# A change to a kernel

A Trainium2 kernel in raw Bass. Each change is traced through the code before it is run; then its result is given, and at the end why.

## The inputs

From the reference program:

~~~python
D_MODEL = 1024
BATCH = 1
SEQ = 256
DEPTH = 2
CTX_LEN = 256
GRID_W = 64
MLA_HEADS = 8
QK_NOPE_DIM = 64
QK_ROPE_DIM = 32
QK_HEAD_DIM = QK_NOPE_DIM + QK_ROPE_DIM
V_HEAD_DIM = 64
Q_LORA_RANK = 256
KV_LORA_RANK = 128
MLA_OUT = MLA_HEADS * V_HEAD_DIM
CONV_DIM = 512
CONV_K = 3
IN_SPLITS = [Q_LORA_RANK,
             Q_LORA_RANK + KV_LORA_RANK,
             Q_LORA_RANK + KV_LORA_RANK + QK_ROPE_DIM,
             Q_LORA_RANK + KV_LORA_RANK + QK_ROPE_DIM + CONV_DIM,
             Q_LORA_RANK + KV_LORA_RANK + QK_ROPE_DIM + 2 * CONV_DIM]
D_IN = Q_LORA_RANK + KV_LORA_RANK + QK_ROPE_DIM + 3 * CONV_DIM
KV_COL_START = Q_LORA_RANK
KV_COL_END = Q_LORA_RANK + KV_LORA_RANK + QK_ROPE_DIM
MIX_WIDTH = MLA_OUT + CONV_DIM
D_FF = 2816
N_MOD = 9
ROPE_BASE = 10000.0
EPS = 1e-6
Q_BLOCK = 128
ATTN_SCALE = 1.0 / math.sqrt(QK_HEAD_DIM)
HEAD_DIM = 64
ROPE_THETA = 10000.0
NEG_INF = -1e30
NA_HEADS = 8
NA_WIN_H = 8
NA_WIN_W = 16
DIFF_HEADS = 4
SWA_BLOCK = 128
def setup_inputs(seed=0):
    out = dict(first_inputs(seed))
    for name, value in second_inputs(seed + 1).items():
        if name != "x":
            out[name + "_2"] = value
    return out
def setup_inputs(seed=0):
    import zlib
    import numpy as np
    out = dict(_drawn_inputs(seed))
    spreads = {}
    factors = {'ctx': 3.274,
     'b_ada': 2.979,
     'q_norm_w': 8.0,
     'kv_norm_w': 8.0,
     'norm1_g_2': 5.319,
     'norm2_g_2': 4.097,
     'na_rpb_2': 8.0,
     'diff_lambda_2': 4.436,
     'diff_subln_g_2': 4.998,
     'swa_sink_2': 8.0}
    for name, (base, spread) in spreads.items():
        noise = np.random.default_rng([zlib.crc32(name.encode()), seed]).standard_normal(out[name].shape)
        drawn = base * np.exp(spread * noise) if base else spread * noise
        out[name] = __import__('jax').numpy.asarray(drawn.astype(out[name].dtype))
    for name, factor in factors.items():
        out[name] = (out[name] * factor).astype(out[name].dtype)
    return out
~~~

## The kernel

This version passes the check below. Parts that the changes do not touch are left out, as marked.

~~~python
from contextlib import ExitStack
import concourse.bass as bass
import numpy as np
from concourse import mybir
F32 = mybir.dt.float32
U32 = mybir.dt.uint32
ALU = mybir.AluOpType
ACT = mybir.ActivationFunctionType
AX = mybir.AxisListType.X
P = 128
D = 1024
KC = D // P
TL, TC = 256, 256
T = TL + TC
LAT, CTX = slice(0, TL), slice(TL, T)
EPS = 1e-6
FF = 2816
FC = FF // P
FH = FC // 2
HEADS = 8
QK, NOPE, ROPE, VD = 96, 64, 32, 64
QRANK, KVRANK = 256, 128
# ... lines 23 to 28 stand in the diff
DIFF_H = 4
SWA_Q, SWA_KV, WINDOW = 16, 4, 128
PH, NKEYS, TOPK = 8, 128, 16
HP = 2 * PH
LAM_INIT = 0.2
NEG = -1e30
LOWEST = -3.4028234663852886e38
SLOTS = 8
UNIT = 2048
BANKS = 8
WORK = 22016
def param_layout():
    sizes = dict(
        norm_w=2 * 3 * KC, b_ada=2 * MOD1 * KC, b_mod=2 * MOD2 * KC, cond1=KC * 2, cond2=KC * 2,
        q_norm=2 * 2, kv_norm=2, conv_w=2 * 3 * CC, final1=KC, norm1=2 * KC, norm2=2 * KC, final2=KC,
        lam=4 * HD, subln=1, sink=SWA_Q, bias=NA_H * 6 * GRID,
        cos1=TL, sin1=TL, cos2=TL, sin2=TL, near=GRID, band=2 * TL, ident=P, iota=P)
    at, out = 0, {}
    for name, n in sizes.items():
        out[name] = (at, n)
# ... lines 49 to 57 stand in the diff
        out += ffn(l, 2)
    peer = lambda l: [(f"peer_q_{l}", 8, UNIT), (f"peer_keys_{l}", 1, UNIT), (f"experts_{l}", P, UNIT)]
    out += [("even_in", 12, UNIT), ("even_v", 4, UNIT), ("even_out", 4, UNIT)] + peer(0)
    out += [("odd_in", 10, UNIT), ("odd_v", 1, UNIT), ("odd_out", 4, UNIT)] + peer(1)
    return out
# ... lines 63 to 66 left out
class Plan:
    def __init__(self):
        self.panel0, self.unit0, self.loads = {}, {}, []
        self.panels = self.units = 0
        sizes = {name: (n, w) for name, n, w in streams()}
        def stage(name, panels, *uses):
            self.panel0[name] = self.panels
            for stream, last in uses:
                n, w = sizes[stream]
                assert len(last) == n, (stream, n, len(last))
                self.unit0[stream] = self.units
# ... lines 78 to 93 stand in the diff
                          (f"ukv_{l}", [46]), (f"out_{l}", out4(47)))
        stage("final1", 1)
        for l, name in ((0, "even"), (1, "odd")):
            nt = (T if l == 0 else TL) // P
            stage(f"{name}_norm", 1)
# ... lines 99 to 108 left out
class Steps:
    def __init__(self, eng, sem):
        self.eng, self.sem, self.n = eng, sem, 0
    def count(self, ins):
        ins.then_inc(self.sem, 1)
        self.n += 1
    def wait(self):
        self.eng.wait_ge(self.sem, self.n)
# ... lines 117 to 119 left out
def wait_for(eng, sem, value):
    if value > 0:
        eng.wait_ge(sem, value)
def spread(ap, axis, n):
    ap = ap.unsqueeze(axis)
    return ap.to_broadcast([n if i == axis else s for i, s in enumerate(ap.shape)])
def build(nc, d, out_dram, stop=None):
    plan = Plan()
    lay, n_params = param_layout()
    with ExitStack() as ctx:
        sb = lambda name, shape: ctx.enter_context(nc.sbuf_tensor(name, shape, F32))
        sem = lambda name: ctx.enter_context(nc.semaphore(name))
        ring = sb("weight_ring", [P, SLOTS, UNIT])
        x = sb("x", [P, KC, T])
        h = sb("h", [P, KC, T])
# ... lines 135 to 142 stand in the diff
        ones = sb("ones", [P, P])
        eps = sb("eps", [P, 1])
        small = sb("small", [P, 64])
        ps = [ctx.enter_context(nc.psum_tensor(f"bank{b}", [P, 512], F32)) for b in range(BANKS)]
        gates_dram = nc.dram_tensor("gates", [P, P, T], F32, kind="Internal").ap()
        def param(name, **dims):
            at, n = lay[name]
            v = params[:, at:at + n]
            if dims:
                names = list(dims)
                v = v.rearrange(f"p ({' '.join(names)}) -> p {' '.join(names)}", **dims)
            return v
        def scratch():
            at = [0]
            def take(*shape):
                n = int(np.prod(shape))
                v = work[:, at[0]:at[0] + n]
                at[0] += n
                assert at[0] <= WORK, at[0]
                if len(shape) > 1:
                    names = "abcd"[:len(shape)]
                    v = v.rearrange(f"p ({' '.join(names)}) -> p {' '.join(names)}", **dict(zip(names, shape)))
                return v
            return take
        tile_picks = param("bias")[:, 0:3 * P].rearrange("p (a t) -> p a t", a=3)
        ident, iota = param("ident"), param("iota")
        neg_lam, lam_tmp, sub_gain = small[:, 0:1], small[:, 1:8], small[:, 8:9]
        row_max, neg_max, row_sum, row_inv = (small[:, 16 + 4 * i:20 + 4 * i] for i in range(4))
        routed = work[:, WORK - 3 * T:].rearrange("p (a t) -> p a t", a=3)
        ones_ready, lam_sums, lam_exps = sem("ones_ready"), sem("lam_sums"), sem("lam_exps")
        params_loaded, x_loaded, ctx2_loaded = sem("params_loaded"), sem("x_loaded"), sem("ctx2_loaded")
        slot_full = [sem(f"slot_full{s}") for s in range(SLOTS)]
# ... lines 175 to 181 stand in the diff
        lora_ready, conv_input, conv_ready = sem("lora_ready"), sem("conv_input"), sem("conv_ready")
        scores_done, max_ready, exp_done = sem("scores_done"), sem("max_ready"), sem("exp_done")
        probs_ready, probs_turned, turned_copied = sem("probs_ready"), sem("probs_turned"), sem("turned_copied")
        outs_done, out_copied = sem("outs_done"), sem("out_copied")
        keys_scored, picks_ready = sem("keys_scored"), sem("picks_ready")
        softmax_in, softmax_out, routed_copied = sem("softmax_in"), sem("softmax_out"), sem("routed_copied")
        first_ready, second_ready = sem("first_ready"), sem("second_ready")
        second_begun, tile_ready, gates_done, gates_copied = sem("second_begun"), sem("tile_ready"), sem("gates_done"), sem("gates_copied")
        gates_stored = [sem(f"gates_stored{b}") for b in range(2)]
        gates_loaded = [sem(f"gates_loaded{b}") for b in range(2)]
        hidden_done, gelu_ready, hidden_ready, acc_added = (
            sem("hidden_done"), sem("gelu_ready"), sem("hidden_ready"), sem("acc_added"))
        result_ready, out_stored = sem("result_ready"), sem("out_stored")
# ... lines 195 to 205 stand in the diff
            stages.append(("norm", f"norm1_{l}", dict(t=T, gain=gain1[:, l, 0], shift=m1(0))))
            stages.append(("ffn", f"ffn1_{l}", dict(t=T, n=1, l=l, gate=gate1[:, l, 0])))
            stages.append(("norm", f"norm2_{l}", dict(t=T, gain=gain1[:, l, 1], shift=m1(3))))
# ... lines 209 to 214 stand in the diff
            last = TL if l == 1 else T
            stages.append(("norm", f"{name}_norm", dict(t=T, gain=gain2[:, l, 0], shift=m2(0))))
            stages.append((name, name, dict(t=last, gate=m2(2))))
            stages.append(("norm", f"peer_norm_{l}", dict(t=last, gain=gain2[:, l, 1], shift=m2(3))))
            stages.append(("peer", f"peer_{l}", dict(t=last, l=l, gate=m2(5))))
        stages.append(("final", "final2", dict(gain=param("final2"))))
        if stop is not None:
            stages = stages[:stop]
# ... lines 223 to 229 stand in the diff
        shared_at = 4 * 520 + 2 * 4 * TL + 4 * TL
        mla_q, mla_k = take(HEADS, T), take(HEADS, T)
        mla_v = take(4, CONV)
        mla_gb = take(CC, T)
        mla_u = take(CC, T)
# ... lines 235 to 242 left out
        take = after_shared()
# ... lines 244 to 248 left out
        take = after_shared()
        sw_q, sw_k, sw_v = take(8, TL), take(2, T), take(4, 256)
        biased_odd = take(4, 520)
        take = scratch()
# ... lines 253 to 261 left out
        take = scratch()
# ... lines 263 to 265 left out
        take = scratch()
# ... lines 267 to 273 left out
        def job(q, k, nk, v, dv, row, dst, scale, prep=None, width=None, first=True, last=True, lam=False):
# ... lines 275 to 312 left out
        for kind, name, s in stages:
            if kind == "mix":
                job_lists[name] = mla_jobs(s["t"])
            elif kind == "even":
                job_lists[name] = even_jobs()
            elif kind == "odd":
                job_lists[name] = odd_jobs()
        at = {}
# ... lines 321 to 334 stand in the diff
                counts["lora"] += 2
                counts["conv"] += 1
                counts["free"] += 47
            if kind == "even":
                counts["square"] += 4
# ... lines 340 to 358 left out
        def _(sp):
            sp.dma_start(params[:], d["params"]).then_inc(params_loaded, 16)
# ... lines 361 to 363 left out
            names = [name for _, name, _ in stages]
            for name, stream, n, w, last in plan.loads:
                if name not in names:
                    break
                u0 = len(freed)
# ... lines 369 to 375 stand in the diff
                    load(u, (u0 + u) % SLOTS, d[stream][u])
                if whole > 1:
                    step = last[SLOTS] - last[0]
                    assert all(last[u + SLOTS] - last[u] == step for u in range((whole - 1) * SLOTS))
                    with sp.Fori(0, whole - 1) as i:
                        for j in range(SLOTS):
                            sp.wait_ge(panel_done, i * step + last[j])
                            load(j, (u0 + j) % SLOTS,
                                 d[stream][bass.ds(i * SLOTS + (SLOTS + j), 1)].rearrange("a p n -> p (a n)"))
                for u in range(SLOTS * whole, n):
                    sp.wait_ge(panel_done, freed[u0 + u - SLOTS])
# ... lines 387 to 389 left out
            else:
                sp.wait_ge(passed["dve"], len(stages))
            sp.dma_start(out_dram, h[:, :, LAT]).then_inc(out_stored, 16)
            sp.wait_ge(out_stored, 16)
        def barrier(eng, me, k):
            eng.drain().then_inc(passed[me], 1)
# ... lines 396 to 401 stand in the diff
            def full(u, more=0):
                pe.wait_ge(slot_full[u % SLOTS], more * 16 + 16 * (u // SLOTS + 1))
            def block_of(u, j, width=P):
                return ring[:, u % SLOTS, j * width:(j + 1) * width]
            def panel(bank, u, j0, src, cols, n=KC):
# ... lines 407 to 434 stand in the diff
                    i = mm(ps[bank][:, 0:cols], ones[:], src, start=k == 0, stop=k == len(srcs) - 1)
                i.then_inc(panel_done, 1)
            def norm_stage(name, s):
                t = s.get("t", TL)
                sum_squares(0, [h[:, kc, 0:t] for kc in range(KC)], t, at[name]["square"])
# ... lines 440 to 456 stand in the diff
                    for j in range(4):
                        pe.wait_ge(ffn_added, i * 4 + (o0 + j + 1))
                        for half in range(2):
                            u = u0 + 2 * j + half
                            full(u, i)
                            for k in range(FH):
                                kc = half * FH + k
                                o = mm(ps[j][:, 0:t], block_of(u, k), ffn_hidden[:, kc, 0:t], start=kc == 0, stop=kc == FC - 1)
                        o.then_inc(panel_done, 1)
            def out_product(name, stream, t, first):
                u0 = plan.unit0[stream]
# ... lines 468 to 472 left out
            def attention(name):
                jobs, m0, n0 = job_lists[name], at[name]["tile"], at[name]["job"]
                o0 = at[name]["out"]
                def scores(n):
                    for t in range(2):
# ... lines 478 to 480 left out
                        mm(ps[m % 4][:, 0:j["nk"]], j["q"][t], j["k"], start=True, stop=True).then_inc(scores_done, 1)
# ... lines 482 to 509 left out
            def projections(name, u0, specs, f0, p=0):
                seen = -1
                for u, j0, n, src, cols in specs:
                    pe.wait_ge(bank_free, f0 + p - 3)
# ... lines 514 to 519 left out
            def value_rows(u0, units, width, f0, p):
                pe.wait_ge(bank_free, f0 + p)
                per = UNIT // width
                for kc in range(KC):
# ... lines 524 to 526 left out
                    for tt in range(4):
                        i = mm(ps[(p + tt) % BANKS][:, 0:width], h[:, kc, tt * P:tt * P + P], block_of(u, kc % per, width),
                               start=kc == 0, stop=kc == KC - 1)
                        if kc == KC - 1:
                            i.then_inc(panel_done, 1)
                return p + 4
            def mix_stage(name, s):
                l, t, f0, q0 = s["l"], s["t"], at[name]["free"], at[name]["square"]
                u0 = plan.unit0[f"in_{l}"]
                p = projections(name, u0, [(0, 0, KC, h, t), (0, KC, KC, h, t), (1, 0, KC, h, T), (1, KC, KC, h, T),
                                           (2, 0, KC, h, T)] + [(3 + c // 2, (c % 2) * KC, KC, h, t) for c in range(CC)], f0)
                pe.wait_ge(bank_free, f0 + p - 3)
                sum_squares(p % BANKS, [mla_sq[:, c, 0:t] for c in range(2)], t, q0)
                pe.wait_ge(bank_free, f0 + p - 2)
# ... lines 541 to 547 left out
                for hd in range(HEADS):
                    pe.wait_ge(bank_free, f0 + p - 3)
                    mm(ps[p % BANKS][0:NOPE, :], ring[:, u % SLOTS, hd * NOPE:(hd + 1) * NOPE], mla_ckv,
                       start=True, stop=True).then_inc(panel_done, 1)
                    p += 1
                for tt in range(4):
                    pe.wait_ge(bank_free, f0 + p - 3)
                    mm(ps[p % BANKS][:, 0:CONV], mla_ckv[:, tt * P:tt * P + P], ring[:, u % SLOTS, CONV:2 * CONV],
                       start=True, stop=True).then_inc(panel_done, 1)
                    p += 1
                pe.wait_ge(bank_free, f0 + p + 4 - 4)
# ... lines 559 to 562 left out
            def even_stage(name, s):
                f0 = at[name]["free"]
                u0 = plan.unit0["even_in"]
# ... lines 566 to 570 left out
                pe.wait_ge(bank_free, f0 + p)
# ... lines 572 to 576 left out
            def odd_stage(name, s):
                f0 = at[name]["free"]
# ... lines 579 to 582 left out
                pe.wait_ge(bank_free, f0 + p)
# ... lines 584 to 586 left out
            def peer_stage(name, s):
                l, t, f0 = s["l"], s["t"], at[name]["free"]
                nt, t0 = t // P, at[name]["ptile"]
                projections(name, plan.unit0[f"peer_q_{l}"], [(c // 2, (c % 2) * KC, KC, h, t) for c in range(HP)], f0)
                pe.wait_ge(bank_free, f0 + 16)
                u = plan.unit0[f"peer_keys_{l}"]
                full(u)
                def key_scores(tt):
                    if tt:
                        pe.wait_ge(keys_scored, 4 * (t0 + tt))
                    for b in range(4):
# ... lines 598 to 600 left out
                        i.then_inc(panel_done, 1)
                key_scores(0)
                for tt in range(nt):
# ... lines 604 to 610 left out
                    i.then_inc(panel_done, 1)
# ... lines 612 to 624 left out
                u0 = plan.unit0[f"experts_{l}"]
# ... lines 626 to 632 left out
                def down(g, n):
                    pe.wait_ge(hidden_ready, n * GROUP + (h0 + 4 + GROUP))
                    for dc in range(KC):
                        pe.wait_ge(acc_added, n * KC + (a0 + dc + 1))
# ... lines 637 to 639 left out
                        o.then_inc(panel_done, 1)
                rounds = P // SLOTS
# ... lines 642 to 649 left out
                        up(0, i + 1, i * SLOTS + SLOTS)
                    down(1, i * 2 + 1)
                with pe.Fori(0, rounds - 1) as i:
                    one_round(i, False)
# ... lines 654 to 660 stand in the diff
                barrier(pe, "pe", i)
        @block.scalar
        def _(act):
            A = nc.scalar.activation
            def norm_stage(name, s):
# ... lines 666 to 668 left out
                for kc in range(KC):
                    A(h[:, kc, 0:t], x[:, kc, 0:t], ACT.Square).then_inc(squares_ready, 1)
                act.wait_ge(panel_done, plan.panel0[name] + 1)
                A(work[:, 0:t], ps[0][:, 0:t], ACT.Sqrt, bias=eps[:, 0:1], scale=1.0 / D).then_inc(root_ready, 1)
                if "shift" in s:
                    for kc in range(KC):
                        act.wait_ge(scaled_ready, at[name]["scaled"] + kc + 1)
                        for half in range(t // TL):
                            c = slice(half * TL, half * TL + TL)
                            A(h[:, kc, c], h[:, kc, c], ACT.Identity, bias=s["shift"][:, kc, half:half + 1],
                              scale=s["gain"][:, kc, half:half + 1])
                if name == "final1":
                    act.wait_ge(ctx2_loaded, 16)
# ... lines 682 to 694 stand in the diff
                def exps(n):
                    j = jobs[n]
                    src = biased_odd if name == "odd" else biased
                    for t in range(2):
# ... lines 699 to 718 left out
            def root(name, k, dst, panel, bank, cols, width):
                act.wait_ge(panel_done, plan.panel0[name] + panel + 1)
                A(dst, ps[bank][:, 0:cols], ACT.Sqrt, bias=eps[:, 0:1], scale=1.0 / width).then_inc(root_ready, 1)
            def mix_stage(name, s):
                t, f0 = s["t"], at[name]["free"]
                for c, (src, cols, p) in enumerate(((mla_cq[:, 0], t, 0), (mla_cq[:, 1], t, 1), (mla_ckv, T, 2))):
                    act.wait_ge(bank_free, f0 + p + 1)
                    A(mla_sq[:, c, 0:cols], src[:, 0:cols], ACT.Square).then_inc(squares_ready, 1)
# ... lines 727 to 729 left out
            def even_stage(name, s):
# ... lines 731 to 733 left out
                for hd in range(DIFF_H):
                    A(sub_sq[:, hd, :], h[:, 4 + hd, :], ACT.Square).then_inc(squares_ready, 1)
# ... lines 736 to 739 left out
            def peer_stage(name, s):
                t, t0, p0 = s["t"], at[name]["ptile"], plan.panel0[name]
                nt = t // P
                for tt in range(nt):
                    if tt:
                        act.wait_ge(picks_ready, t0 + tt)
                    for b in range(4):
                        act.wait_ge(panel_done, p0 + 16 + keys_panel(tt) + b + 1)
                        A(sc[:, 4 * b:4 * b + 4, :].rearrange("p a b -> p (a b)"), ps[b][:, :], ACT.Copy).then_inc(keys_scored, 1)
                    act.wait_ge(softmax_in, t0 + tt + 1)
                    A(soft, soft, ACT.Exp).then_inc(softmax_out, 1)
                    act.wait_ge(panel_done, p0 + 16 + picks_panel(tt, nt) + 1)
# ... lines 752 to 754 left out
                with act.Fori(0, nt) as i:
                    for half in range(2):
                        act.wait_ge(gates_stored[half], i * 16 + 16 * (t0 + 1))
# ... lines 758 to 762 left out
                        act.wait_ge(gates_copied, i * 32 + (8 + g0 + 16 * half + 16))
                        act.dma_start(gates_dram[:, :, bass.ds(i * P + half * 64, 64)].rearrange("f s t -> s f t"),
                                      gate_tile[:, half]).then_inc(gates_stored[half], 16)
                for half in range(2):
                    act.wait_ge(gates_stored[half], 16 * (t0 + nt + 1))
                h0 = at[name]["peer"] * P
                with act.Fori(0, P // 4) as i:
                    for j in range(4):
                        act.wait_ge(hidden_done, i * 4 + (h0 + j + 1))
                        act.wait_ge(hidden_ready, i * 4 + (h0 + j + 1))
                        A(gelu_out[:, j, 0:t], ps[j][:, 0:t], ACT.Gelu).then_inc(gelu_ready, 1)
            act.wait_ge(params_loaded, 16)
            for k in range(2):
                A(cond[:, k], param(f"cond{k + 1}", a=KC, b=2), ACT.Silu).then_inc(cond_ready, 1)
# ... lines 777 to 785 stand in the diff
                barrier(act, "act", i)
        @block.vector
        def _(dve):
# ... lines 789 to 815 stand in the diff
                                               spread(param(w, l=2, c=KC)[:, l], 2, 2), ALU.add, ALU.mult)
                dve.wait_ge(lam_exps, 1)
                link(V.tensor_tensor(lam_tmp[:, 4:5], lam_tmp[:, 3:4], lam_tmp[:, 2:3], ALU.subtract))
                V.tensor_scalar(neg_lam, lam_tmp[:, 4:5], -LAM_INIT, None, ALU.add)
# ... lines 820 to 822 left out
            def norm_stage(name, s):
# ... lines 824 to 827 left out
                if "shift" in s:
                    for kc in range(KC):
                        V.tensor_tensor(h[:, kc, 0:t], x[:, kc, 0:t], r, ALU.mult).then_inc(scaled_ready, 1)
                else:
                    dst = x if name == "final1" else h
                    for kc in range(KC):
                        V.scalar_tensor_tensor(dst[:, kc, 0:t], x[:, kc, 0:t], s["gain"][:, kc:kc + 1], r,
                                               ALU.mult, ALU.mult).then_inc(scaled_ready, 1)
# ... lines 836 to 838 left out
            def add_to_x(src_bank, gate, kc, t):
                for half in range(t // TL):
                    c = slice(half * TL, half * TL + TL)
                    i = V.scalar_tensor_tensor(x[:, kc, c], ps[src_bank][:, c], gate[:, kc, half:half + 1], x[:, kc, c],
                                               ALU.mult, ALU.add)
# ... lines 844 to 860 stand in the diff
                o0 = at[name]["out"]
                src = biased_odd if name == "odd" else biased
                def maxima(n):
                    j = jobs[n]
                    for t in range(2):
# ... lines 866 to 870 left out
                        if j["prep"]:
                            kind, hd = j["prep"]
                            if kind == "na":
                                add = param("bias", h=NA_H, i=6, c=GRID)[:, hd, 2 - 2 * t:6 - 2 * t, :].rearrange("p i c -> p (i c)")
                            else:
                                add = param("band", a=2, b=TL)[:, t]
# ... lines 877 to 881 left out
                        V.tensor_scalar(neg_max[:, k:k + 1], row_max[:, k:k + 1], -scale, None, ALU.mult).then_inc(max_ready, 1)
# ... lines 883 to 895 left out
                def out_copy(n):
                    j = jobs[n]
                    if j["last"]:
                        o = o0 + sum(k["last"] for k in jobs[:n])
                        dve.wait_ge(outs_done, at[name]["job"] + n + 1)
                        V.tensor_copy(j["dst"], ps[6 + o % 2][j["row"]:j["row"] + j["dv"], 0:TL]).then_inc(out_copied, 1)
# ... lines 902 to 915 left out
            def arrived(name, p):
                dve.wait_ge(panel_done, plan.panel0[name] + p + 1)
            def mix_stage(name, s):
# ... lines 919 to 921 left out
                for p, (dst, cols) in enumerate(((mla_cq[:, 0], t), (mla_cq[:, 1], t), (mla_ckv, T))):
                    arrived(name, p)
                    V.tensor_copy(dst[:, 0:cols], ps[p][:, 0:cols]).then_inc(bank_free, 1)
                arrived(name, 3)
                steps.count(V.tensor_copy(mla_kpe[pe_rows, CTX], ps[3][pe_rows, CTX]))
                V.tensor_tensor(rope_a[pe_rows, 0], ps[3][pe_rows, LAT], cos[pe_rows, :], ALU.mult).then_inc(bank_free, 1)
# ... lines 928 to 930 left out
                V.tensor_tensor(mla_kpe[pe_rows, LAT], rope_a[pe_rows, 0], rope_b[pe_rows, 0], ALU.add).then_inc(bank_free, 1)
# ... lines 932 to 948 left out
                for c in range(CC):
# ... lines 950 to 953 left out
                    V.tensor_tensor(mla_u[:, c, 0:t], mla_gc[:, 0:t], ps[(12 + 2 * c) % BANKS][:, 0:t], ALU.mult).then_inc(bank_free, 1)
# ... lines 955 to 974 left out
            def rotated_chunks(name, p, dst, chunks, ctx_too):
                for c in range(chunks):
# ... lines 977 to 980 left out
                    rope(dst[:, c, LAT], name, p, slice(0, P), param("cos2"), param("sin2")).then_inc(bank_free, 2)
                    p += 2
                return p
            def copied_panels(name, p, dsts):
                for dst in dsts:
                    arrived(name, p)
                    V.tensor_copy(dst, ps[p % BANKS][:, 0:dst.shape[1]]).then_inc(bank_free, 1)
# ... lines 988 to 1013 left out
            def peer_stage(name, s):
                l, t, t0, p0 = s["l"], s["t"], at[name]["ptile"], plan.panel0[name]
                nt = t // P
                copied_panels(name, 0, [pq[:, c, 0:t] for c in range(HP)])
                for tt in range(nt):
# ... lines 1019 to 1063 left out
                    V.tensor_tensor(picks[:, 2], soft, spread(soft_inv, 2, TOPK), ALU.mult).then_inc(picks_ready, 1)
# ... lines 1065 to 1067 left out
                with dve.Fori(0, nt) as i:
                    dve.wait_ge(second_ready, i * n_sub + (s0 + 1))
                    dve.wait_ge(first_ready, i * n_sub + (s0 + 1))
                    V.tensor_copy(tile_picks, routed[:, :, bass.ds(i * P, P)]).then_inc(tile_ready, 1)
# ... lines 1072 to 1080 left out
                for half in range(2):
                    dve.wait_ge(gates_stored[half], 16 * (t0 + nt + 1))
                link(V.memset(acc[:, :, :], 0.0))
                q0 = p0 + 16 + 5 * nt
                def hide(j, n, more):
                    g = j // GROUP
                    if j % GROUP == 0:
                        dve.wait_ge(gates_loaded[g], more * 16 + 16 * (b0 * 16 + 1))
# ... lines 1089 to 1091 left out
                def add(n):
                    dve.wait_ge(acc_added, n * KC + (a0 + 4))
                    for dc in range(KC):
                        dve.wait_ge(panel_done, n * KC + (q0 + dc + 1))
                        V.tensor_tensor(acc[:, dc, 0:t], acc[:, dc, 0:t], ps[4 + dc % 4][:, 0:t], ALU.add).then_inc(acc_added, 1)
                rounds = P // SLOTS
# ... lines 1098 to 1111 left out
                for kc in range(KC):
                    for half in range(t // TL):
                        c = slice(half * TL, half * TL + TL)
                        V.scalar_tensor_tensor(x[:, kc, c], acc[:, kc, c], s["gate"][:, kc, half:half + 1], x[:, kc, c], ALU.mult, ALU.add)
            dve.wait_ge(params_loaded, 16)
# ... lines 1117 to 1123 stand in the diff
            V.memset(gain1[:, 0, 0], 0.0).then_inc(hidden_ready, 4)
            V.memset(gain1[:, 0, 1], 0.0).then_inc(acc_added, 4)
# ... lines 1126 to 1132 stand in the diff
                barrier(dve, "dve", i)
        @block.gpsimd
        def _(pool):
            G = nc.gpsimd
            steps = Steps(pool, pool_step)
            def mix_stage(name, s):
                l, t = s["l"], s["t"]
                w = param("conv_w", l=2, k=3, c=CC)[:, l]
                pool.wait_ge(panel_done, plan.panel0[name] + 19)
# ... lines 1142 to 1158 left out
            def peer_stage(name, s):
# ... lines 1160 to 1170 left out
                for half in range(2):
                    pool.wait_ge(gates_stored[half], 16 * (t0 + nt + 1))
# ... lines 1173 to 1180 left out
            none = lambda name, s: None
# ... lines 1182 to 1200 left out
def lay_out(a):
    def pairs(w):
        k, m = w.shape
        return w.reshape(k // P, P, m // 2 // P, 2, P).transpose(2, 1, 3, 0, 4).reshape(m // 2 // P, P, -1)
    def feature(v):
        v = np.asarray(v)
        return np.moveaxis(v.reshape(*v.shape[:-1], -1, P), -1, 0).reshape(P, -1)
    def tokens(v):
        return v.reshape(TL, KC, P).transpose(2, 1, 0)
# ... lines 1210 to 1222 stand in the diff
        chunk = lambda c: conv0 + c * P + np.arange(P)
        low = n_kv - NOPE + np.arange(P)
        turned_low = low.copy()
        turned_low[NOPE:QK] = turned_columns(n_kv, ROPE // 4)
# ... lines 1227 to 1278 left out
    dc = np.arange(GRID)[None, None, :] - col[:, None, None] + GRID - 1
# ... lines 1280 to 1288 left out
    lay, n = param_layout()
    packed = np.zeros((P, n), np.float32)
    for name, (at, size) in lay.items():
# ... lines 1292 to 1305 left out
~~~

## The check

Each version is built for the chip and then run in the instruction-level simulator with its race detector on. The run must end, and the outputs must be finite and agree with the reference within bounds. A version can fail by a data race, a semaphore race, a deadlock, NaN or inf, wrong values, a read of memory that it has not written, or a refusal by the build. The simulator fills memory that was never written with NaN and refuses most reads of bytes that still belong to an earlier tile. The race detector takes semaphore waits and drains, with what follows from them, as order. Queue order serves between TensorE's matmuls and transposes, except in the row-tile case below; on another engine it does not order a compute instruction's write after an earlier compute instruction's read, whatever the distance. It also counts as data races, when nothing orders them, two engines on one PSUM bank and 32-partition quadrant, reads included; two matmuls from different row tiles of one tiling mode into one bank and quadrant; and two Pool instructions in which different Q7 cores both read or both write the same 16 partitions, the cores being counted from each operand's start partition. A wait on an engine's compute instruction covers its earlier compute instructions. Most reads of SBUF or PSUM bytes last written under another tensor's name are refused, padding included.

## Change 1, to the kernel above

~~~diff
--- before.py
+++ after.py
@@ -23,6 +23,13 @@
 CONV = 512
 CC = CONV // P
 MOD1, MOD2 = 9, 6
+TILES = 4
+COLS = 512
+PER_ROUND = TILES * COLS // P
+MODS = 2 * (MOD1 + MOD2) * KC
+ROUNDS = MODS // PER_ROUND
+EARLY = [0, 1, 2, 3, 4, 13, 14]
+BESIDE = {"ffn1_0": [5, 6], "ffn2_0": [7, 8], "ffn1_1": [9, 10], "ffn2_1": [11, 12]}
 GRID = 64
 NA_H, NA_W = 8, 16
 HD = 64
@@ -49,9 +56,8 @@
         at += n
     return out, at
 def streams():
-    ffn = lambda l, n: [(f"ffn{n}_in_{l}", FC, UNIT), (f"ffn{n}_out_{l}", 2 * KC, FH * P)]
-    out = [(f"ada_{l}", MOD1 * KC // 2, UNIT) for l in range(2)]
-    out += [(f"mod_{l}", MOD2 * KC // 2, UNIT) for l in range(2)]
+    ffn = lambda l, n: [(f"ffn{n}_in_{l}", FC + KC * len(BESIDE[f"ffn{n}_{l}"]), UNIT), (f"ffn{n}_out_{l}", 2 * KC, FH * P)]
+    out = [("mods", KC * len(EARLY), UNIT)]
     for l in range(2):
         out += ffn(l, 1)
         out += [(f"in_{l}", 9, UNIT), (f"uq_{l}", 2, UNIT), (f"ukv_{l}", 1, D), (f"out_{l}", 4, UNIT)]
@@ -78,16 +84,21 @@
                 self.loads.append((name, stream, n, w, [self.panels + p + 1 for p in last]))
                 self.units += n
             self.panels += panels
-        for l in range(2):
-            stage(f"mod1_{l}", 9, (f"ada_{l}", [u // 4 for u in range(36)]))
-        for l in range(2):
-            stage(f"mod2_{l}", 6, (f"mod_{l}", [u // 4 for u in range(24)]))
+        stage("mods", len(EARLY), ("mods", [u // KC for u in range(KC * len(EARLY))]))
+        paired = KC * len(BESIDE["ffn1_0"])
+        in_last = []
+        for f in range(FC):
+            rounds_before = min(f // KC, paired // KC)
+            in_last.append(2 * f + 1 + rounds_before)
+            if f < paired:
+                in_last.append(2 * (f // KC * KC + KC) + f // KC)
+        n_in = 2 * FC + paired // KC
         out4 = lambda p: [p + 2 * u + 1 for u in range(4)]
         for l in range(2):
             for n in (1, 2):
                 stage(f"norm{2 * n - 1}_{l}", 1)
-                stage(f"ffn{n}_{l}", 2 * FC + KC, (f"ffn{n}_in_{l}", [2 * f + 1 for f in range(FC)]),
-                      (f"ffn{n}_out_{l}", [2 * FC + u // 2 for u in range(2 * KC)]))
+                stage(f"ffn{n}_{l}", n_in + KC, (f"ffn{n}_in_{l}", in_last),
+                      (f"ffn{n}_out_{l}", [n_in + u // 2 for u in range(2 * KC)]))
                 if n == 1:
                     stage(f"norm2_{l}", 1)
                     stage(f"mix_{l}", 55, (f"in_{l}", [1, 3, 4, 6, 8, 12, 14, 16, 18]), (f"uq_{l}", [26, 34]),
@@ -135,8 +146,9 @@
         work = sb("work", [P, WORK])
         params = sb("params", [P, n_params])
         cond = sb("cond", [P, 2, KC, 2])
-        mod1 = sb("mod1", [P, 2, MOD1 * KC, 2])
-        mod2 = sb("mod2", [P, 2, MOD2 * KC, 2])
+        mods = sb("mods", [P, MODS, 2])
+        mod1 = mods[:, 0:2 * MOD1 * KC].rearrange("p (l v) b -> p l v b", l=2)
+        mod2 = mods[:, 2 * MOD1 * KC:].rearrange("p (l v) b -> p l v b", l=2)
         gain1 = sb("gain1", [P, 2, 3, KC, 2])
         gate1 = sb("gate1", [P, 2, 3, KC, 2])
         gain2 = sb("gain2", [P, 2, 2, KC, 2])
@@ -175,7 +187,7 @@
         panel_done = sem("panel_done")
         passed = {e: sem(f"{e}_passed") for e in ("pe", "act", "dve", "pool")}
         dve_step, pool_step = sem("dve_step"), sem("pool_step")
-        cond_ready, mod_ready = sem("cond_ready"), sem("mod_ready")
+        cond_ready, rows_copied, rows_turned, mods_ready = sem("cond_ready"), sem("rows_copied"), sem("rows_turned"), sem("mods_ready")
         squares_ready, root_ready, scaled_ready = sem("squares_ready"), sem("root_ready"), sem("scaled_ready")
         silu_ready, pair_free, ffn_added = sem("silu_ready"), sem("pair_free"), sem("ffn_added")
         bank_free = sem("bank_free")
@@ -195,11 +207,8 @@
         stages = []
         def norms():
             return len([s for s in stages if s[0] in ("norm", "final")])
-        for l in range(2):
-            stages.append(("mod", f"mod1_{l}", dict(stream=f"ada_{l}", out=mod1, l=l, n=MOD1 * KC, cond=0, bias="b_ada")))
-        for l in range(2):
-            stages.append(("mod", f"mod2_{l}", dict(stream=f"mod_{l}", out=mod2, l=l, n=MOD2 * KC, cond=1, bias="b_mod")))
-        stages.append(("gains", "gains", {}))
+        stages.append(("mods", "mods", dict(rounds=EARLY)))
+        stages.append(("gains", "gains1_0", dict(l=0)))
         for l in range(2):
             m1 = lambda v, l=l: mod1[:, l, v * KC:(v + 1) * KC, :]
             last = TL if l == 1 else T
@@ -209,6 +218,7 @@
             stages.append(("mix", f"mix_{l}", dict(t=last, l=l, gate=gate1[:, l, 1])))
             stages.append(("norm", f"norm3_{l}", dict(t=last, gain=gain1[:, l, 2], shift=m1(6))))
             stages.append(("ffn", f"ffn2_{l}", dict(t=last, n=2, l=l, gate=gate1[:, l, 2])))
+            stages.append(("gains", f"gains1_{l + 1}", dict(l=l + 1)))
         stages.append(("final", "final1", dict(gain=param("final1"))))
         for l, name in ((0, "even"), (1, "odd")):
             m2 = lambda v, l=l: mod2[:, l, v * KC:(v + 1) * KC, :]
@@ -223,7 +233,7 @@
         counts = dict(norm=0, ffn=0, free=4, square=0, root=0, lora=0, conv=0, tile=0, job=0, out=0, mod=0,
                       peer=0, ptile=0, step=0, sub16=0, scaled=0, half=0)
         take = scratch()
-        ffn_hidden, ffn_silu = take(FC, T), take(2, T)
+        ffn_hidden, ffn_silu, mod_rows = take(FC, T), take(2, T), take(len(EARLY), COLS)
         take = scratch()
         probs, turned = take(4, 520), take(2, 4, TL)
         rope_a, rope_b = take(2, TL), take(2, TL)
@@ -321,14 +331,15 @@
         for i, (kind, name, s) in enumerate(stages):
             at[name] = dict(counts)
             at[name]["stage"] = i
-            if kind == "mod":
-                counts["mod"] += 1
+            if kind == "mods":
+                counts["mod"] += len(s["rounds"])
             if kind in ("norm", "final"):
                 counts["square"] += KC
                 counts["root"] += 1
                 counts["scaled"] += KC
             if kind == "ffn":
                 counts["ffn"] += 1
+                counts["mod"] += len(BESIDE[name])
             if kind == "mix":
                 counts["square"] += 3
                 counts["root"] += 2
@@ -369,7 +380,7 @@
                 freed += last
                 def load(u, slot, src):
                     sp.dma_start(ring[:, slot, 0:w], src).then_inc(slot_full[slot], 16)
-                whole = n // SLOTS if n >= 3 * SLOTS else 1
+                whole = n // SLOTS if name == "mods" or name.startswith("peer") else 1
                 for u in range(min(SLOTS, n)):
                     if u0 + u >= SLOTS:
                         sp.wait_ge(panel_done, freed[u0 + u - SLOTS])
@@ -396,6 +407,8 @@
             for other in passed:
                 if other != me:
                     eng.wait_ge(passed[other], k + 1)
+        def gate_panel(name, f, p0):
+            return p0 + 2 * f + min(f // KC, len(BESIDE[name]))
         @block.tensor
         def _(pe):
             mm = nc.tensor.matmul
@@ -407,28 +420,34 @@
                 for kc in range(n):
                     i = mm(ps[bank][:, 0:cols], block_of(u, j0 + kc), src[:, kc, 0:cols], start=kc == 0, stop=kc == n - 1)
                 i.then_inc(panel_done, 1)
-            def mod_stage(name, s):
-                c = cond[:, s["cond"]]
-                u0, n = plan.unit0[s["stream"]], s["n"] // 2
+            def mod_unit(u, more, kc, r):
+                full(u, more)
+                for j in range(TILES):
+                    trunk = int((TILES * r + j) * (COLS // P) >= 2 * MOD1 * KC)
+                    i = mm(ps[4][32 * j:32 * j + 2, :], cond[:, trunk, kc, :], ring[:, u % SLOTS, j * COLS:(j + 1) * COLS],
+                           start=kc == 0, stop=kc == KC - 1, skip_group_check=True)
+                if kc == KC - 1:
+                    i.then_inc(panel_done, 1)
+            def turn_rows(name, rounds):
+                for k in range(len(rounds)):
+                    m = at[name]["mod"] + k
+                    pe.wait_ge(rows_copied, m + 2)
+                    wait_for(pe, mods_ready, m - 1)
+                    for c in range(COLS // P):
+                        i = nc.tensor.transpose(ps[5 + m % 2][:, c * P:(c + 1) * P], mod_rows[:, k, c * P:(c + 1) * P], ident)
+                    i.then_inc(rows_turned, 1)
+            def mods_stage(name, s):
                 pe.wait_ge(cond_ready, 2)
-                def round_of(us, more, b):
-                    for j, u in enumerate(us):
-                        full(u, more)
-                        for m in range(2):
-                            for kc in range(KC):
-                                k = 2 * j + m
-                                i = mm(ps[b][:, 2 * k:2 * k + 2], block_of(u, m * KC + kc), c[:, kc, :],
-                                       start=kc == 0, stop=kc == KC - 1)
-                    i.then_inc(panel_done, 1)
-                p0 = plan.panel0[name]
-                whole = n // SLOTS
-                with pe.Fori(0, whole) as i:
-                    for half in range(2):
-                        pe.wait_ge(mod_ready, i * 2 + (p0 + half + 1))
-                        round_of([u0 + 4 * half + j for j in range(4)], i, half)
-                for r in range(2 * whole, n // 4):
-                    pe.wait_ge(mod_ready, p0 + r + 1)
-                    round_of([u0 + 4 * r + j for j in range(4)], 0, r % 2)
+                u0 = plan.unit0["mods"]
+                def rounds(k0, n, r):
+                    with pe.Fori(0, n) as i:
+                        pe.wait_ge(rows_copied, i + (k0 + 1))
+                        for kc in range(KC):
+                            mod_unit(u0 + KC * k0 + kc, i, kc, r)
+                first = [r for r in EARLY if (TILES * r + TILES) * (COLS // P) <= 2 * MOD1 * KC]
+                rounds(0, len(first), first[0])
+                rounds(len(first), len(EARLY) - len(first), EARLY[-1])
+                turn_rows(name, s["rounds"])
             def sum_squares(bank, srcs, cols, q0):
                 for k, src in enumerate(srcs):
                     pe.wait_ge(squares_ready, q0 + k + 1)
@@ -440,17 +459,22 @@
             def ffn_stage(name, s):
                 t, f0, o0 = s["t"], at[name]["ffn"] * FC, at[name]["ffn"] * KC
                 u0 = plan.unit0[f"ffn{s['n']}_in_{s['l']}"]
-                def gate_up(j, more, f):
-                    pe.wait_ge(pair_free, f + (f0 + 1))
-                    full(u0 + j, more)
+                def gate_up(u, more, j, f):
+                    pe.wait_ge(pair_free, f + (f0 + 3))
+                    full(u, more)
                     for m in range(2):
-                        panel(2 * (j % 4) + m, u0 + j, m * KC, h, t)
-                whole = FC // SLOTS
-                with pe.Fori(0, whole) as i:
-                    for j in range(SLOTS):
-                        gate_up(j, i, i * SLOTS + j)
-                for f in range(whole * SLOTS, FC):
-                    gate_up(f, 0, f)
+                        panel(2 * (j % 2) + m, u, m * KC, h, t)
+                beside = BESIDE[name]
+                for k, r in enumerate(beside):
+                    for j in range(KC):
+                        u = u0 + 2 * (KC * k + j)
+                        gate_up(u, 0, j, KC * k + j)
+                        if j == 0:
+                            pe.wait_ge(rows_copied, at[name]["mod"] + k + 1)
+                        mod_unit(u + 1, 0, j, r)
+                for f in range(KC * len(beside), FC):
+                    gate_up(u0 + KC * len(beside) + f, 0, f, f)
+                turn_rows(name, beside)
                 pe.wait_ge(pair_free, f0 + FC + 4)
                 u0 = plan.unit0[f"ffn{s['n']}_out_{s['l']}"]
                 with pe.Fori(0, 2) as i:
@@ -654,7 +678,7 @@
                 one_round(rounds - 1, True)
             pe.wait_ge(ones_ready, 1)
             pe.wait_ge(params_loaded, 16)
-            kinds = dict(mod=mod_stage, norm=norm_stage, final=norm_stage, ffn=ffn_stage, mix=mix_stage,
+            kinds = dict(mods=mods_stage, norm=norm_stage, final=norm_stage, ffn=ffn_stage, mix=mix_stage,
                          even=even_stage, odd=odd_stage, peer=peer_stage, gains=lambda name, s: None)
             for i, (kind, name, s) in enumerate(stages):
                 kinds[kind](name, s)
@@ -682,13 +706,10 @@
             def ffn_stage(name, s):
                 t, f0, p0 = s["t"], at[name]["ffn"] * FC, plan.panel0[name]
                 def silu(j, f):
-                    act.wait_ge(panel_done, f * 2 + (p0 + 1))
+                    act.wait_ge(panel_done, gate_panel(name, f, p0) + 1)
                     act.wait_ge(pair_free, f + (f0 + 3))
-                    A(ffn_silu[:, j % 2, 0:t], ps[2 * (j % 4)][:, 0:t], ACT.Silu).then_inc(silu_ready, 1)
-                with act.Fori(0, FC // SLOTS) as i:
-                    for j in range(SLOTS):
-                        silu(j, i * SLOTS + j)
-                for f in range(FC // SLOTS * SLOTS, FC):
+                    A(ffn_silu[:, j % 2, 0:t], ps[2 * (j % 2)][:, 0:t], ACT.Silu).then_inc(silu_ready, 1)
+                for f in range(FC):
                     silu(f, f)
             def attention(name):
                 jobs, m0, n0 = job_lists[name], at[name]["tile"], at[name]["job"]
@@ -777,9 +798,11 @@
             act.wait_ge(x_loaded, 32)
             none = lambda name, s: None
             def gains_stage(name, s):
+                if s["l"] < 2:
+                    return
                 act.wait_ge(lam_sums, 1)
                 A(lam_tmp[:, 2:4], lam_tmp[:, 0:2], ACT.Exp).then_inc(lam_exps, 1)
-            kinds = dict(mod=none, gains=gains_stage, norm=norm_stage, final=norm_stage, ffn=ffn_stage, mix=mix_stage,
+            kinds = dict(mods=none, gains=gains_stage, norm=norm_stage, final=norm_stage, ffn=ffn_stage, mix=mix_stage,
                          even=even_stage, odd=lambda name, s: attention(name), peer=peer_stage)
             for i, (kind, name, s) in enumerate(stages):
                 kinds[kind](name, s)
@@ -789,27 +812,40 @@
             V = nc.vector
             steps = Steps(dve, dve_step)
             link = steps.link
-            def mod_stage(name, s):
-                bias = param(s["bias"], l=2, n=s["n"])[:, s["l"]]
+            bias_all = params[:, lay["b_ada"][0]:lay["b_ada"][0] + MODS]
+            def take_rounds(name, rounds):
+                for k, r in enumerate(rounds):
+                    m = at[name]["mod"] + k
+                    dve.wait_ge(rows_turned, m + 1)
+                    chunks = slice(PER_ROUND * r, PER_ROUND * r + PER_ROUND)
+                    tiles = lambda ap: ap.rearrange("p (j c) b -> p j c b", j=TILES)
+                    V.tensor_tensor(tiles(mods[:, chunks, :]),
+                                    ps[5 + m % 2][:, :].rearrange("p (c j r) -> p j c r", j=TILES, r=32)[:, :, :, 0:2],
+                                    tiles(spread(bias_all[:, chunks], 2, 2)), ALU.add).then_inc(mods_ready, 1)
+            def mods_stage(name, s):
                 p0 = plan.panel0[name]
-                for r in range(s["n"] // 8):
-                    dve.wait_ge(panel_done, p0 + r + 1)
-                    V.tensor_tensor(s["out"][:, s["l"], 8 * r:8 * r + 8, :], ps[r % 2][:, 0:16].rearrange("p (a b) -> p a b", b=2),
-                                    spread(bias[:, 8 * r:8 * r + 8], 2, 2), ALU.add).then_inc(mod_ready, 1)
+                with dve.Fori(0, len(EARLY)) as i:
+                    dve.wait_ge(panel_done, i + (p0 + 1))
+                    V.tensor_scalar(mod_rows[:, bass.ds(i, 1), :].rearrange("p a n -> p (a n)"), ps[4][:, :], 1.0, None, ALU.mult)\
+                        .then_inc(rows_copied, 1)
+                take_rounds(name, s["rounds"])
             def gains_stage(name, s):
+                l = s["l"]
+                dve.wait_ge(mods_ready, at[name]["mod"])
+                if l < 2:
+                    m = mod1[:, l].rearrange("p (v c) b -> p v c b", c=KC)
+                    w = param("norm_w", l=2, n=3, c=KC)[:, l]
+                    for n in range(3):
+                        V.scalar_tensor_tensor(gain1[:, l, n], m[:, 3 * n + 1], 1.0, spread(w[:, n], 2, 2), ALU.add, ALU.mult)
+                        V.tensor_scalar(gate1[:, l, n], m[:, 3 * n + 2], 1.0 if n == 1 else 0.5, None, ALU.mult)
+                    return
                 lam = param("lam", a=4, b=HD)
                 for k in range(2):
                     steps.count(V.tensor_tensor(work[:, k * HD:(k + 1) * HD], lam[:, 2 * k], lam[:, 2 * k + 1], ALU.mult))
                 steps.wait()
                 V.tensor_reduce(lam_tmp[:, 0:2], work[:, 0:2 * HD].rearrange("p (a b) -> p a b", a=2), AX, ALU.add)\
                     .then_inc(lam_sums, 1)
-                dve.wait_ge(mod_ready, 2 + 30)
                 for l in range(2):
-                    m = mod1[:, l].rearrange("p (v c) b -> p v c b", c=KC)
-                    w = param("norm_w", l=2, n=3, c=KC)[:, l]
-                    for n in range(3):
-                        V.scalar_tensor_tensor(gain1[:, l, n], m[:, 3 * n + 1], 1.0, spread(w[:, n], 2, 2), ALU.add, ALU.mult)
-                        V.tensor_scalar(gate1[:, l, n], m[:, 3 * n + 2], 1.0 if n == 1 else 0.5, None, ALU.mult)
                     m = mod2[:, l].rearrange("p (v c) b -> p v c b", c=KC)
                     for n, w in enumerate(("norm1", "norm2")):
                         V.scalar_tensor_tensor(gain2[:, l, n], m[:, 3 * n + 1], 1.0,
@@ -844,17 +880,19 @@
                 return i
             def ffn_stage(name, s):
                 t, f0, p0 = s["t"], at[name]["ffn"] * FC, plan.panel0[name]
-                def gated(j, f, dst):
-                    dve.wait_ge(silu_ready, f + (f0 + 1))
-                    dve.wait_ge(panel_done, f * 2 + (p0 + 2))
-                    V.tensor_tensor(dst, ffn_silu[:, j % 2, 0:t], ps[2 * (j % 4) + 1][:, 0:t], ALU.mult).then_inc(pair_free, 1)
-                with dve.Fori(0, FC // SLOTS) as i:
-                    for j in range(SLOTS):
-                        gated(j, i * SLOTS + j, ffn_hidden[:, bass.ds(i * SLOTS + j, 1), 0:t].rearrange("p a t -> p (a t)"))
-                for f in range(FC // SLOTS * SLOTS, FC):
-                    gated(f, f, ffn_hidden[:, f, 0:t])
+                beside = BESIDE[name]
+                for f in range(FC):
+                    dve.wait_ge(silu_ready, f0 + f + 1)
+                    dve.wait_ge(panel_done, gate_panel(name, f, p0) + 2)
+                    V.tensor_tensor(ffn_hidden[:, f, 0:t], ffn_silu[:, f % 2, 0:t], ps[2 * (f % 2) + 1][:, 0:t], ALU.mult)\
+                        .then_inc(pair_free, 1)
+                    k = (f + 1) // KC - 1
+                    if (f + 1) % KC == 0 and k < len(beside):
+                        dve.wait_ge(panel_done, gate_panel(name, f, p0) + 3)
+                        V.tensor_copy(mod_rows[:, k, :], ps[4][:, :]).then_inc(rows_copied, 1)
+                take_rounds(name, beside)
                 for dc in range(KC):
-                    dve.wait_ge(panel_done, p0 + 2 * FC + dc + 1)
+                    dve.wait_ge(panel_done, p0 + 2 * FC + len(beside) + dc + 1)
                     add_to_x(dc % 4, s["gate"], dc, t).then_inc(ffn_added, 1)
             def attention(name):
                 jobs, m0 = job_lists[name], at[name]["tile"]
@@ -1117,7 +1155,7 @@
             V.memset(eps[:, :], EPS).then_inc(pair_free, 4)
             V.memset(small[:, :], 0.0).then_inc(ffn_added, 4)
             V.memset(gain2[:, 0, 0], 0.0).then_inc(bank_free, 4)
-            V.memset(gain2[:, 0, 1], 0.0).then_inc(mod_ready, 2)
+            V.memset(ps[4][:, :], 0.0).then_inc(rows_copied, 1)
             V.memset(gain2[:, 1, 0], 0.0).then_inc(gates_copied, 8)
             V.memset(gain2[:, 1, 1], 0.0).then_inc(gates_stored[0], 16)
             V.memset(gain1[:, 1, 0], 0.0).then_inc(gates_stored[1], 16)
@@ -1126,7 +1164,7 @@
             V.memset(gain1[:, 0, 2], 0.0).then_inc(gates_done, 4)
             V.memset(gain1[:, 1, 1], 0.0).then_inc(first_ready, 1)
             V.memset(gain1[:, 1, 2], 0.0).then_inc(second_ready, 1)
-            kinds = dict(mod=mod_stage, gains=gains_stage, norm=norm_stage, final=norm_stage, ffn=ffn_stage, mix=mix_stage,
+            kinds = dict(mods=mods_stage, gains=gains_stage, norm=norm_stage, final=norm_stage, ffn=ffn_stage, mix=mix_stage,
                          even=even_stage, odd=odd_stage, peer=peer_stage)
             for i, (kind, name, s) in enumerate(stages):
                 kinds[kind](name, s)
@@ -1210,13 +1248,20 @@
     def row_blocks(w, units):
         k, m = w.shape
         return w.reshape(units, k // P // units, P, m).transpose(0, 2, 1, 3).reshape(units, P, -1)
-    d = {}
+    groups = [w[l].reshape(KC, P, -1, COLS)[:, :, g] for w in (a["w_ada"], a["w_mod_2"]) for l in range(2)
+              for g in range(w.shape[2] // COLS)]
+    def mod_round(r):
+        return np.stack(groups[TILES * r:TILES * r + TILES], axis=2).reshape(KC, P, UNIT)
+    d = {"mods": np.concatenate([mod_round(r) for r in EARLY])}
     n_kv = QRANK + KVRANK
     for l in range(2):
-        d[f"ada_{l}"], d[f"mod_{l}"] = pairs(a["w_ada"][l]), pairs(a["w_mod_2"][l])
         for n in (1, 2):
             w = a[f"w_ffn{n}_in"][l].reshape(KC, P, 2, FC, P).transpose(3, 1, 2, 0, 4)
-            d[f"ffn{n}_in_{l}"] = w.reshape(FC, P, UNIT)
+            w = w.reshape(FC, P, UNIT)
+            beside = np.concatenate([mod_round(r) for r in BESIDE[f"ffn{n}_{l}"]])
+            n_beside = len(beside)
+            pair = np.stack([w[:n_beside], beside], axis=1).reshape(2 * n_beside, P, UNIT)
+            d[f"ffn{n}_in_{l}"] = np.concatenate([pair, w[n_beside:]])
             w = a[f"w_ffn{n}_out"][l].reshape(2, FH, P, KC, P).transpose(3, 0, 2, 1, 4)
             d[f"ffn{n}_out_{l}"] = w.reshape(2 * KC, P, FH * P)
         conv0 = n_kv + ROPE
~~~

### Trace

1. The diff in order:
 - Constants: `TILES=4`, `COLS=512`, `PER_ROUND=16`, `MODS=240`, `ROUNDS=15`, seven `EARLY` rounds, two `BESIDE` rounds per ffn.
 - `streams`: ffn in-streams grow from 22 to 38 units; `mods` has 56 units.
 - `Plan`: new `in_last`, `n_in`, panel numbering.
 - Buffers: `mods` replaces `mod1`/`mod2`, which become views; `mod_rows` is added in `work`.
 - Semaphores: `rows_copied`, `rows_turned`, `mods_ready` replace `mod_ready`.
 - Stages: `mods`, `gains1_0`, `gains1_1`, `gains1_2`; counts of `mod`.
 - SP loader: `whole` is 1 for ffn streams.
 - PE: `mod_unit` (bank 4), `turn_rows` (banks 5 and 6), `mods_stage`, a new `ffn_stage` on banks 0-3.
 - ACT: `silu` unrolled, banks 0 and 2.
 - DVE: `take_rounds`, `mods_stage`, split gains, new ffn; `memset(ps[4])` feeds `rows_copied`.
 - Host: `mod_round`, interleaved `pair`.

2. Space and coverage. `work` takes 22*512 + 2*512 + 7*512 = 15872 of 22016 floats. `gains1_0` needs chunks 0-71, so rounds 0-4, all early. `gains1_1` needs chunks 72-143, so rounds 4-8, complete after ffn2_0. `gains1_2` needs rounds 9-14, where 13 and 14 are early and 9-12 sit beside ffn layer 1. The `trunk` test `(4r+j)*4 >= 144` turns at r=9, and the two loops use r=0 and r=14. This closes.

3. Mods stage, bank 4. `rows_copied` starts at 1 from the memset. Round i waits for i+1: round 0 passes on the memset, round 3 needs copies 0-2, and round 6 (second loop, k0=5, i=1) waits for 7, so copies 0-5. DVE copies after `panel_done >= i+1`. The four outputs at partitions 0, 32, 64 and 96 lie in separate quadrants, so `start` in one does not clear another; the Trainium skill's PSUM page puts the zero region at bank times written quadrants. Rows 2-31 of each quadrant were written by the memset before the full-bank copy. No race.

4. Mods stage ring. `last` is `u // 8`, and `whole = 7`, so `step = last[8]-last[0] = 1`. Unit 8 waits for panel 1, the end of round 0, whose eight units are exactly the eight slots. PE waits for `16*(i+1)` in the first loop and `16*6+16*i` in the second. This closes: a round fits the ring.

5. Transposes. For m=0, PE waits for `rows_copied >= 2`; for m=6, 8, the last copy. Bank `5+m%2` is reused after `mods_ready >= m-1`, meaning round m-2 was read. DVE waits for `rows_turned >= m+1`. Order is sound.

6. Does `take_rounds` read the right columns? Transpose c writes columns c*128 on, and row 32j+b lands at c*128+32j+b. The destination chunk is 4j+c, as the host stacks groups `TILES*r+j`. The destination view is `p j c b`, and the source is `"p (c j r) -> p j c r"`, indexed j first too. Destination (j=0,c=1) reads column 128, which is group 0 chunk 1.

7. ffn panel counts. `gate_panel` for f=7 is p0+14, and the copy waits for p0+17, the mod panel. For f=8, it is p0+17, and silu waits for p0+18. For f=21, p0+44, and its multiply waits for p0+46; `n_in` = 46. These agree. Bank 4: k=0 of ffn1_0 waits for `rows_copied >= 8`, met by 1+7; k=1 waits for 9.

8. ffn pair banks. `pair_free` starts at 4; `gate_up` at f waits for f+3 (f0=0), so f-1 multiplies are done, including f-2, the last user of bank pair f%2. Silu buffers follow the same count. No race.

9. ffn ring, first stage ffn1_0. The mods stage has 7 panels and norm1_0 has 1, so p0=8; unit0 is 56. `in_last` begins 1, 16, 3, 16, 5, 16, ... : gate unit 2f is released at 2f+1, while every mod unit of round 0 is released at `2*(0+8)+0 = 16`. With the two additions of 1 and the base, `freed` for in-stream unit 1 is 8+16+1 = 25.

10. Is the round still within the ring? It now spans 16 units, eight gate and eight mod, over 8 slots. SP loads units 0-7 after panels up to 7. Unit 8 waits for unit 0's release, `panel_done >= 10`, met after f=0. Unit 9, the mod unit for kc=4, goes to slot 1 and executes `sp.wait_ge(panel_done, freed[u0 + u - SLOTS])` with u=9, that is 25.

11. PE side. For j=0 to 3 it consumes units 0-7 and raises `panel_done` to 8+8 = 16; `mod_unit` increments only under `if kc == KC - 1`. At j=4, unit 8 is loaded, the gate and up panels raise it to 18, then `full(u, more)` waits for unit 9 in slot 1.

12. Can anything else reach 25? `panel_done` is raised by PE only in the printed lines, and PE is blocked at 18. The eighth mod unit is unit 15, which SP loads after unit 9. ACT and DVE finish f=4; ACT then waits for a panel of f=5, and DVE for the silu of f=5. The remaining shortfall is seven panels. SP waits for PE and PE waits for SP: a closed cycle.

13. Does a branch of the loader escape it? `whole = n // SLOTS if name == "mods" or name.startswith("peer") else 1` gives 1 for ffn1_0, so unit 9 falls into `for u in range(SLOTS * whole, n)` with exactly that wait. No escape, and timing does not matter.

14. Ranking. The ring cycle in steps 9-13 is certain on every schedule and stops the run in ffn1_0. No race was found in the stages before it. The expected outcome is a hang at in-stream unit 9 of ffn1_0.

Verdict before the run: it deadlocks (chance of passing: 2 in 100).

### Result

The version deadlocked.

~~~text
DeadlockException: Deadlock detected!
simulate(): machine quiescent with 21 timeline(s) still parked — deadlock:
  Core 0: PE waits for SP, SP waits for PE.
  The program has branches, so an instruction said to be still to come may never run.
  Core 0: PE is stuck at I-1230 (Matmult, kernel.py:427): slot_full1 (Sem107) is 128 and must be >= 144. SP I-157 (DMACopy, kernel.py:382) would add 16, but SP is stuck at it; 40 more instructions would add to it.
  Core 0: SP is stuck at I-157 (DMACopy, kernel.py:382): panel_done (Sem114) is 18 and must be >= 25. PE I-1243 (Matmult, kernel.py:421) would add 1, but comes 12 instructions after I-1230, where PE is stuck; 512 more instructions would add to it.
  Core 0: PL is stuck at I-15316 (EventSemaphore, just before kernel.py:1186): pe_passed (Sem115) is 3 and must be >= 4. PE I-1732 (Drain, just before kernel.py:454) would add 1, but comes 448 instructions after I-1230, where PE is stuck; 22 more instructions would add to it.
  Core 0: ACT is stuck at I-8488 (EventSemaphore, just before kernel.py:711): panel_done (Sem114) is 18 and must be >= 19. PE I-1243 (Matmult, kernel.py:421) would add 1, but comes 12 instructions after I-1230, where PE is
~~~

## Trying a fix

Steps 9-12 found it: SP I-157, panel_done 18 of 25; PE I-1230, slot_full1 128 of 144. A mod unit needs release at the next panel, index 2f+2+f//KC, which PE order covers. Also mended: `whole` is 0 for one-unit peer_keys, which likely loads it twice.

~~~diff
--- before.py
+++ after.py
@@ -92,5 +92,5 @@
             in_last.append(2 * f + 1 + rounds_before)
             if f < paired:
-                in_last.append(2 * (f // KC * KC + KC) + f // KC)
+                in_last.append(2 * f + 2 + f // KC)
         n_in = 2 * FC + paired // KC
         out4 = lambda p: [p + 2 * u + 1 for u in range(4)]
@@ -381,5 +381,5 @@
                 def load(u, slot, src):
                     sp.dma_start(ring[:, slot, 0:w], src).then_inc(slot_full[slot], 16)
-                whole = n // SLOTS if name == "mods" or name.startswith("peer") else 1
+                whole = n // SLOTS if n >= 3 * SLOTS and not name.startswith("ffn") else 1
                 for u in range(min(SLOTS, n)):
                     if u0 + u >= SLOTS:
~~~

Unit 9 now waits for panel 8+2+1 = 11, raised by the gate panel of f=1, whose unit 2 is already loaded. At f=7 and f=15 the formula still names the mod panel, so no panel number moves. The loops for mods and experts keep their counts, and peer_keys loads once. The risk left is a second fault in the unreached stages, above all in the modulation values, which only the final comparison tests. Chance of passing: 80 in 100.

The patched version passed the check.

The run confirms that with both hunks the check passes; the patched version was not run on a chip. The patch cures the fault: the earlier release is still after the unit's matmuls. It gives up no part of the change. `mod_unit` could instead signal every unit, at the price of renumbering panels. The `whole` hunk was tested only together with the first, and its double load rests partly on left-out lines 387 to 389.

## Why change 1 failed

The deciding rule comes from the code: a round spans twice as many units as the ring has slots, so none of its first eight units, whose slots the round's own later units reuse, may wait for the round's end. The last eight may: their slots are reused only after the round. Before the change each ffn in-unit was released by its own panels, so the fault could not arise.

The Trainium skill's TensorE page says matmuls complete in program order, so a later panel covers a mod unit that signals nothing itself. A chip would hang too: both waits are plain semaphore waits that nothing can meet.

For the loader, the first-fill loop and the tail loop must not overlap: a stream shorter than the ring needs `whole` of at least 1. The old `n >= 3 * SLOTS` condition gave it that.

The trace in hindsight. The forecast was right, and steps 9 to 13 decided it. Step 9's "two additions of 1" is a slip: `self.panels + p + 1` adds 1 once, as its own sum shows. Step 6 reads the printed views rightly: they pair source index (j, c) with destination index (j, c). The patched version keeps that line and its comparison passed. The pass alone does not show that the modulation values are exact.

Step 13 tested the loader line for ffn1_0 alone. For the one-unit peer_keys streams `whole` is 0, and the tail loop starts again at unit 0. The trace missed that likely second fault, and no run shows its effect.

To carry over. When a second stream is interleaved into a ring-buffered one, compare each unit's release with the first later unit that reuses its slot. If that unit must be consumed before the release can be signalled, loader and consumer deadlock.
